# A change to a kernel

A Trainium2 kernel in raw Bass. Each change is traced through the code before it is run; then its result is given, and at the end why.

## The inputs

From the reference program:

~~~python
D_MODEL = 1024
BATCH = 1
SEQ = 512
DEPTH = 2
HEAD_DIM = 64
N_GROUP_HEADS = 4
GROUP_WIDTH = N_GROUP_HEADS * HEAD_DIM
MIX_WIDTH = 4 * GROUP_WIDTH
MLA_Q_RANK = 256
MLA_KV_RANK = 128
MLA_NOPE = 64
MLA_ROPE = 32
MLA_V = 64
SWA_KV_HEADS = 2
SWA_WINDOW = 128
IDX_HEADS = 8
IDX_DIM = 32
DSA_TOPK = 256
FOX_HEADS = 4
D_FF = 4 * D_MODEL
ROPE_THETA = 10000.0
Q_BLOCK = 128
EPS = 1e-6
IN_SPLITS = (
    MLA_Q_RANK, MLA_KV_RANK, MLA_ROPE,
    GROUP_WIDTH, SWA_KV_HEADS * HEAD_DIM, SWA_KV_HEADS * HEAD_DIM,
    GROUP_WIDTH, GROUP_WIDTH, GROUP_WIDTH, IDX_HEADS * IDX_DIM, IDX_DIM, IDX_HEADS,
    GROUP_WIDTH, GROUP_WIDTH, GROUP_WIDTH, FOX_HEADS,
)
IN_WIDTH = sum(IN_SPLITS)
DEPTH_2 = 1
HEADS_PER_GROUP = 8
ATTN_GROUPS = ((128, 1), (512, 4), (2048, 16))
N_GROUPS = len(ATTN_GROUPS)
N_ATTN_HEADS = N_GROUPS * HEADS_PER_GROUP
ATTN_WIDTH = HEADS_PER_GROUP * HEAD_DIM
QKV_WIDTH = N_GROUPS * 3 * ATTN_WIDTH
BLOCK = 128
POOL_WINDOWS = (2, 4, 8, 16)
def setup_inputs(seed=0):
    out = dict(first_inputs(seed))
    for name, value in second_inputs(seed + 1).items():
        if name != "x":
            out[name + "_2"] = value
    return out
def setup_inputs(seed=0):
    import zlib
    import numpy as np
    out = dict(_drawn_inputs(seed))
    spreads = {}
    factors = {'mla_q_norm': 8.0,
     'mla_kv_norm': 6.039,
     'swa_sinks': 8.0,
     'fox_b_f': 2.867,
     'norm_g_2': 3.683,
     'b_ada_2': 8.0,
     'pool_scale_2': 3.308}
    for name, (base, spread) in spreads.items():
        noise = np.random.default_rng([zlib.crc32(name.encode()), seed]).standard_normal(out[name].shape)
        drawn = base * np.exp(spread * noise) if base else spread * noise
        out[name] = __import__('jax').numpy.asarray(drawn.astype(out[name].dtype))
    for name, factor in factors.items():
        out[name] = (out[name] * factor).astype(out[name].dtype)
    return out
~~~

## The kernel

This version passes the check below. Parts that the changes do not touch are left out, as marked.

~~~python
from contextlib import ExitStack
import itertools
import math
import numpy as np
import concourse.bass as bass
from concourse import mybir
F32 = mybir.dt.float32
F32R = mybir.dt.float32r
BF16 = mybir.dt.bfloat16
ALU = mybir.AluOpType
ACT = mybir.ActivationFunctionType
AX = mybir.AxisListType
P = 128
D_MODEL = 1024
SEQ = 512
DEPTH = 2
TT = SEQ // P
KT = D_MODEL // P
D_FF = 4 * D_MODEL
# ... lines 20 to 39 left out
HALF_K = KT // 2
# ... lines 41 to 44 left out
PROJ_JOBS = 6
OUT_JOB = PROJ_JOBS
FFN_JOB = OUT_JOB + 2
FFN_GROUPS = 4
UP_JOBS = 2
# ... lines 50 to 61 stand in the diff
    order = [("U", 0, n) for n in range(4)]
    for g in range(FFN_GROUPS):
        more = g + 1 < FFN_GROUPS
# ... lines 65 to 71 stand in the diff
FFN_AT = {piece: n for n, piece in enumerate(FFN_ORDER)}
LAYER_HALVES = 2 * len(FFN_ORDER)
LAYER_PRODUCTS = FFN_GROUPS * NP
LAYER_UPS = 4 * FFN_GROUPS
assert len(FFN_ORDER) % 2 == 0
# ... lines 77 to 90 left out
def number_turns():
    qk, pt, taker = {}, {}, []
    def add(places, key, who):
        places[key] = len(taker)
        taker.append(who)
# ... lines 96 to 122 left out
SIDE = ([("L",)] + [("U", t) for t in range(TT)] + [("K",)]
# ... lines 124 to 127 left out
def units(n):
    return {"L": ("st", "s"), "U": ("s", "s"), "K": ("st", "s"), "P": ("to", "t"), "F": ("s", ""), "M": ("s", "s")}[SIDE[n][0]]
def number_units(odd):
    at = {}
# ... lines 132 to 174 left out
    before = np.where(j > i, 0.0, NEG)
# ... lines 176 to 194 left out
COL_GP = COL_GA + D_MODEL
# ... lines 196 to 201 left out
UNIT0 = DEPTH * LAYER_UNITS
PIECE0 = DEPTH * LAYER_PIECES
TR0 = DEPTH * LAYER_TR
SM2_POOL = 0
SC0 = DEPTH * LAYER_SC
OV0 = DEPTH * LAYER_OV
# ... lines 208 to 256 left out
ROLES = ("B11", "B12", "B22", "B21", "T2")
def next_roles(at):
    return {"B11": at["B12"], "B12": at["B22"], "B22": at["B21"], "B21": at["T2"], "T2": at["B11"]}
def raw_places():
    orders, roles = [list(range(RAW_SLOTS))], []
    for l in range(DEPTH):
        s = orders[-1]
        at = dict(zip(ROLES, (MORE_RAW, s[0], s[1], s[2], s[3])))
        for g in range(FFN_GROUPS):
            roles.append(at)
            at = next_roles(at)
        at = roles[-1]
        orders.append([at["T2"], at["B12"], at["B11"], at["B21"]])
# ... lines 270 to 273 left out
def role_slot(l, g, role):
    return RAW_ROLES[FFN_GROUPS * l + g][role]
def up_slot(l, g, n):
    return RAW_ORDER[l][n] if g == 0 else role_slot(l, g - 1, ("T2", "B12", "T2", "B11")[n])
def product_slot(l, g, p):
    role = PRODUCTS[p][1]
    return role_slot(l, g, {"T3": "B12", "T1": "B11", "T4": "B21"}.get(role, role))
def ffn_loads(l):
    order = [("U", 0, n) for n in range(4)] + [("B", 0, role) for role in ROLES[:4]]
    for g in range(1, FFN_GROUPS):
        order += [("U", g, n) for n in range(4)] + [("B", g, role) for role in ROLES[:4]]
    return order
def load_slot(l, what):
    kind, g, n = what
    return up_slot(l, g, n) if kind == "U" else role_slot(l, g, n)
def count_loads():
    counts, at = [0] * (RAW_SLOTS + 1), {}
    def add(key, slot, parts=1):
        counts[slot] += 16 * parts
        at[key] = counts[slot]
    for l in range(DEPTH):
# ... lines 295 to 298 left out
    for c in range(TOTAL_PIECES - PIECE0):
        add((DEPTH, c), raw_slot(DEPTH, c))
# ... lines 301 to 307 left out
        self.eng, self.sem, self.n = eng, sem, 0
# ... lines 309 to 318 left out
        self.nc, self.at = nc, at
    def place(self, name, shape, dt=F32):
        t = self.nc.alloc_sbuf_tensor_at(name, shape, dt, offset=self.at)
        self.at += -(-(2 if dt == BF16 else 4) * math.prod(shape[1:]) // 32) * 32
        return t
    def align(self):
        self.at = -(-self.at // LINE) * LINE
def build(nc, A, out):
    ctx = ExitStack()
    with ctx:
        def sem(name):
            return ctx.enter_context(nc.semaphore(name))
# ... lines 331 to 352 left out
        c_col = base.place("c_col", [P, KT])
# ... lines 354 to 357 left out
        X = base.place("X", [P, TT, D_MODEL])
# ... lines 359 to 362 left out
        room = Room(nc, hT_at)
        h_hi, h_lo = room.place("h_hi", [P, KT, SEQ], F32R), room.place("h_lo", [P, KT, SEQ], F32R)
        free_at = room.at
        room = Room(nc, hT_at)
# ... lines 367 to 370 left out
        room = Room(nc, free_at)
# ... lines 372 to 407 left out
        room = Room(nc, xn_at)
        junk = room.place("junk", [P, TT, D_MODEL])
        def block_tile(where, name, dt):
            return where.place(name, [P, HALF_K, SEQ // 2], dt)
        room = Room(nc, free_at)
# ... lines 413 to 416 left out
        low_of["A11_kept"], low_of["S1"], low_of["S4"], low_of["A22"] = (
            block_tile(again_low, n, F32R) for n in ("a11_kept", "s1_low", "s4_low", "a22_low"))
        sum_of = {"A11": hidden[:, 0], "A21": hidden[:, 1], "S1": hidden[:, 1], "A12": hidden[:, 2], "S4": hidden[:, 2],
                  "A22": hidden[:, 3]}
        low_of["A12"] = block_tile(room, "a12_low", F32R)
        xn2_at = room.at
        high_of = {"A12": block_tile(room, "a12_high", F32R)}
        low_of["A11"] = block_tile(room, "a11_low", F32R)
        high_of["S2"] = block_tile(room, "s2_high", F32R)
        low_at = room.at
        low_of["S2"] = block_tile(room, "s2_low", F32R)
        s2_end = room.at
        sum_of["S2"] = block_tile(Room(nc, low_at), "s2_sum", F32)
        low_of["S3"] = block_tile(room, "s3_low", F32R)
        sum_of["S3"] = block_tile(Room(nc, s2_end), "s3_sum", F32)
        high_of["S3"] = block_tile(room, "s3_high", F32R)
        high_of["A11"] = high_of["S4"] = block_tile(room, "a11_high", F32R)
        high_of["S1"], high_of["A22"] = block_tile(room, "s1_high", F32R), block_tile(room, "a22_high", F32R)
# ... lines 435 to 444 stand in the diff
        room = Room(nc, xn2_at)
        xn2 = room.place("xn2", [P, TT, D_MODEL])
        h_full = room.place("h_full", [P, 2, SEQ])
        last_at = room.at
        room = Room(nc, free_at)
# ... lines 450 to 460 left out
        def again(at, name, dt=F32, shape=(P, 4, SEQ)):
# ... lines 462 to 472 left out
        room = Room(nc, last_at)
        gate_row, gain_row = room.place("gate_row", [P, D_MODEL]), room.place("gain_row", [P, D_MODEL])
# ... lines 475 to 513 left out
        sum_made = {n: sem(f"{n.lower()}_made") for n in ("T1", "T2", "T3", "T4", "S1", "S2", "S3", "S4")}
        act_high = {a: sem(f"{a.lower()}_high_ready") for a, _ in PRODUCTS}
        act_low = {a: sem(f"{a.lower()}_low_ready") for a, _ in PRODUCTS}
        squared, bank_summed, sum_taken, half_spent = (
            sem(n) for n in ("squared", "bank_summed", "sum_taken", "half_spent"))
        dve_step = sem("dve_step")
        b2_loaded, gain2_loaded = sem("b2_loaded"), sem("gain2_loaded")
        rel_ready, line_filled, line_ready, line_saved = (
            sem(n) for n in ("rel_ready", "line_filled", "line_ready", "line_saved"))
        skew_saved, bias_loaded = sem("skew_saved"), sem("bias_loaded")
        c_loaded, ada_loaded, ada_free, ada_ready = (sem(n) for n in ("c_loaded", "ada_loaded", "ada_free", "ada_ready"))
        mod_filled, mod_taken, scaled_ready = sem("mod_filled"), sem("mod_taken"), sem("scaled_ready")
        half_squared, xn2_ready = sem("half_squared"), sem("xn2_ready")
        x_added, gated, tail_rooted, left_ready = sem("x_added"), sem("gated"), sem("tail_rooted"), sem("left_ready")
        x_scaled, hot_loaded, pool_w_loaded = sem("x_scaled"), sem("hot_loaded"), sem("pool_w_loaded")
        mod_ready, full_ready, neg2_ready, prob2_ready = (
            sem(n) for n in ("mod_ready", "full_ready", "neg2_ready", "prob2_ready"))
        combine_max, combine_exp = sem("combine_max"), sem("combine_exp")
        even2_filled, odd2_filled, even2_taken, odd2_taken = (
# ... lines 533 to 537 left out
        def product_no(l, g, p):
            return l * LAYER_PRODUCTS + NP * g + p
        def blocks_upto(a, l, g):
            return (l * FFN_GROUPS + g) * (1 if a in WHOLE else 2)
        def piece_source(l, piece):
            kind, g, n = piece
            return raw_at(up_slot(l, g, n) if kind == "U" else product_slot(l, g, n))
        def wait_source(eng, l, piece, hh):
            kind, g, n = piece
            if kind == "U":
                eng.wait_ge(raw_loaded[up_slot(l, g, n)], LOADED[l, piece])
            elif PRODUCTS[n][1][0] == "T":
                eng.wait_ge(sum_made[PRODUCTS[n][1]], 2 * (l * FFN_GROUPS + g) + hh + 1)
            else:
                role = PRODUCTS[n][1]
# ... lines 553 to 555 left out
        def wait_up_split(eng, l, g, n, hh=1):
            eng.wait_ge(ups_low, 2 * (l * LAYER_UPS + 4 * g + n) + hh + 1)
        def wait_product_split(eng, l, g, p, hh=1):
# ... lines 559 to 561 left out
        def wait_taken(eng, l, g, p, r=1):
            eng.wait_ge(sum_taken, 2 * product_no(l, g, p) + r + 1)
        def wait_raw_free(sp, l, slot_c):
            g = FFN_GROUPS - 1
            if slot_c == 0:
                wait_product_split(sp, l, g, P_S2)
                sp.wait_ge(sum_made["T1"], 2 * (l * FFN_GROUPS + g) + 2)
                sp.wait_ge(sum_made["T4"], 2 * (l * FFN_GROUPS + g) + 2)
            else:
                wait_product_split(sp, l, g, (None, P_S3, P_S1, P_A22)[slot_c])
        def weights2(job, half):
            if job < U_JOB:
                g, s = B2_GROUPS[(job - QKV) // 3], (job - QKV) % 3
                w, c0, k0 = A["w_in_2"], COL_QKV + (3 * g + s) * D_ATTN, half * HALF_K
            elif job < BRANCH:
                c0 = {Z_JOB: COL_Z, U_JOB: COL_U, ZP_JOB: COL_ZP, GATE_JOBS: COL_GA, GATE_JOBS + 1: COL_GA + 512,
                      GATE_JOBS + 2: COL_GP, GATE_JOBS + 3: COL_GP + 512}[job]
                w, k0 = A["w_in_2"], half * HALF_K
            elif job < OUT2:
                w, c0, k0 = A["w_pool_br_2"] if half else A["w_attn_br_2"], 512 * (job - BRANCH), 0
            else:
                w, c0, k0 = A["w_out_2"], 512 * (job - OUT2), half * HALF_K
# ... lines 584 to 587 left out
        def second_params(sp):
            sp.wait_ge(tr_drained, TR0 + PAIR_CREDIT)
            column = lambda v: v.rearrange("(k p) -> p k", p=P)
            for dst, src in (
                (gain_row[:], A["final_norm"].unsqueeze(0).broadcast_to([P, D_MODEL])),
                (norm_col[:], column(A["norm_g_2"][0, :])),
                (mod_b[:], column(A["b_ada_2"][0, 0:2 * D_MODEL])),
                (gate_row[:], A["b_ada_2"][0:1, 2 * D_MODEL:3 * D_MODEL].broadcast_to([P, D_MODEL])),
                (pool_gain[:], column(A["pool_scale_2"][0, :])),
                (inv_count[:], c_count[:, :, :]),
            ):
                sp.dma_start(dst, src, allow_slow_non_contiguous=True).then_inc(b2_loaded, 16)
        def second_loads(sp):
            for job in range(OUT2 + 2):
                for half in range(2):
                    c = 2 * job + half
                    if c < RAW_SLOTS:
                        wait_raw_free(sp, DEPTH - 1, c)
                    else:
                        sp.wait_ge(low_ready, PIECE0 + c + 1)
                    s = raw_slot(DEPTH, c)
                    sp.dma_start(raw[:, s], weights2(job, half)).then_inc(raw_loaded[s], 16)
                if job == QKV + 1:
# ... lines 611 to 616 left out
                    sp.dma_start(pool_w, A["pool_w_2"][0].rearrange("g c e -> c g e")).then_inc(pool_w_loaded, 16)
                    sp.wait_ge(x_scaled, 1)
                    sp.dma_start(gain_row[:], A["final_g_2"].unsqueeze(0).broadcast_to([P, D_MODEL])
# ... lines 620 to 658 left out
        def second_scalar(act, last_piece):
            def ahead(job, half):
                c = 2 * (job + 1) + half
                s = raw_slot(DEPTH, c)
                if job + 1 < OUT2 + 1:
                    act.wait_ge(raw_loaded[s], LOADED[DEPTH, c])
# ... lines 665 to 670 left out
                else:
                    act.wait_ge(half_used, DEPTH * LAYER_JOBS + job + 1 - (2 if job >= OUT2 else 0))
                act.activation(w_hi[:, c % SPLIT_SLOTS], raw[:, s], ACT.Copy).then_inc(high_ready, 1)
            second_squares(act, 6, 8)
            act.wait_ge(var_ready, DEPTH + 1)
# ... lines 676 to 760 left out
            for j in range(2):
                at = slice(512 * j, 512 * j + 512)
                for t in range(TT):
                    act.wait_ge(x_added, TT * j + t + 1)
                    act.activation(xn2[:, t, at], X[:, t, at], ACT.Square, scale=D_MODEL ** -0.5,
                                   accum_out=halves[:, j, 0, t:t + 1]).then_inc(half_squared, 1)
                    if j:
                        if t:
                            left_half(t - 1)
                        act.wait_ge(var_ready, DEPTH + 1 + t + 1)
                        act.activation(std[:, t:t + 1], var[:, t:t + 1], ACT.Sqrt).then_inc(std_ready, 1)
            left_half(TT - 1)
        def second_vector(dve, step, root, normal_rows):
# ... lines 774 to 777 left out
            def scaled_row(t):
                dve.wait_ge(std_ready, DEPTH + 1 + t + 1)
# ... lines 780 to 785 left out
                dve.scalar_tensor_tensor(X[:, t, 512:D_MODEL], X[:, t, 512:D_MODEL], r, gain_row[:, 512:D_MODEL],
                                         ALU.mult, ALU.mult).then_inc(out_ready, 1)
            def gate_weights():
                for half in range(2):
                    c = 2 * (OUT2 + 1) + half
                    s = raw_slot(DEPTH, c)
                    dve.wait_ge(raw_loaded[s], LOADED[DEPTH, c])
                    gate = gate_row[:, 512:D_MODEL].unsqueeze(1).broadcast_to([P, HALF_K, 512])
# ... lines 794 to 800 left out
            dve.engine_nop().then_inc(var_ready, 1)
            dve.wait_ge(std_ready, DEPTH + 1)
# ... lines 803 to 938 left out
            dve.engine_nop().then_inc(split_ready, 1)
# ... lines 940 to 976 left out
        def second_tensor(pe, three, product, in_rows, in_columns, turn):
# ... lines 978 to 981 left out
            pe.wait_ge(ada_ready, 1)
            pe.wait_ge(bank_drained, UNIT0 + UNITS_CREDIT)
            for k in range(2 * KT):
                ins = pe.matmul(G[:, 1, k:k + 1], ada_sum[:, P * k:P * k + P], ones[:, 0:1], start=True, stop=True)
            ins.then_inc(mod_filled, 1)
            for n in range(2):
                at = slice(2 * D_MODEL + 512 * n, 2 * D_MODEL + 512 * n + 512)
                ins = pe.matmul(G[:, 2 + n, :], ones, ada_sum[:, at], start=True, stop=True)
# ... lines 990 to 1105 left out
        def head_rows(p, what, e, t):
# ... lines 1107 to 1109 left out
            if g == "A":
# ... lines 1111 to 1113 left out
        def head_width(p):
            return {"D": FOX_K, "A": MLA_QK, "C": P}[PAIRS[p][0]]
# ... lines 1116 to 1119 left out
        def score_scale(p):
            return (MLA_QK if PAIRS[p][0] == "A" else HD) ** -0.5
# ... lines 1122 to 1128 left out
        def mixed(g, n):
            return {"D": mixT_da, "A": mixT_da, "B": mixT_bc, "C": mixT_bc}[g][:, n + (2 if g in "AC" else 0), :]
# ... lines 1131 to 1139 left out
        def _(sp):
# ... lines 1141 to 1147 left out
            for l in range(DEPTH):
                number = l * LAYER_PIECES
                for c in range(FIRST_GROUP_PIECE):
# ... lines 1151 to 1155 left out
                    if job < PROJ_JOBS:
                        at = 0
                        for c0, c1 in PROJ_PARTS[job]:
                            sp.dma_start(raw[:, slot, :, at:at + c1 - c0], cols(A["w_in"], l, half, c0, c1)
                                         ).then_inc(raw_loaded[slot], 16)
                            at += c1 - c0
                    else:
                        n0 = 512 * (job - OUT_JOB)
                        sp.dma_start(raw[:, slot], cols(A["w_out"], l, half, n0, n0 + 512)
                                     ).then_inc(raw_loaded[slot], 16)
                    if c == 0 and l == 0:
                        for t in range(TT):
                            sp.dma_start(X[:, t, :], A["x"][0, P * t:P * t + P, :]).then_inc(x_loaded[t], 16)
# ... lines 1169 to 1172 left out
                    if c == 1 and l:
                        sp.wait_ge(tr_drained, l * LAYER_TR + PAIR_CREDIT)
                        sp.dma_start(gain1[:], A["norm1"][l].rearrange("(k p) -> p k", p=P), allow_slow_non_contiguous=True
                                     ).then_inc(gain1_loaded, 16)
                    if c == (1 if l else 3):
                        for dst, src in (
                            (gain2[:], A["norm2"][bass.ds(l, 1), :].rearrange("l (k p) -> p (l k)", p=P)),
                            (q_gain[:], A["mla_q_norm"][bass.ds(l, 1), :].rearrange("l (k p) -> p (l k)", p=P)),
                            (kv_gain[:], A["mla_kv_norm"][bass.ds(l, 1), :].rearrange("l (k p) -> p (l k)", p=P)),
                            (sinks[:], A["swa_sinks"][bass.ds(l, 1), :].broadcast_to([P, HEADS])),
                            (gate_bias[:], A["fox_b_f"][bass.ds(l, 1), :].broadcast_to([P, HEADS])),
                        ):
                            sp.dma_start(dst, src, allow_slow_non_contiguous=True).then_inc(params_loaded, 16)
                    if c == 3 and l == 0:
                        sp.dma_start(hot[0:NUM_BUCKETS + 1], c_hot[:, :, :]).then_inc(hot_loaded, 16)
                        sp.dma_start(rel_row[0:NUM_BUCKETS, :], A["rel_bias_2"]).then_inc(hot_loaded, 16)
                        sp.dma_start(c_col[:], A["c_2"][0, :].rearrange("(k p) -> p k", p=P),
                                     allow_slow_non_contiguous=True).then_inc(c_loaded, 16)
# ... lines 1191 to 1197 left out
                    if c == 7:
                        sp.dma_start(w_uq[:], A["mla_w_uq"][bass.ds(l, 1), :, :].rearrange("l (k p) n -> p (l k) n", p=P)
                                     ).then_inc(mla_w_loaded, 16)
                        sp.dma_start(w_ukv[:], A["mla_w_ukv"][bass.ds(l, 1), :, :].rearrange("l p n -> p (l n)")
                                     ).then_inc(mla_w_loaded, 16)
                def load_up(g, n):
                    j, half = n // 2, n % 2
                    kh = slice(half * HALF_K, (half + 1) * HALF_K)
                    n0 = D_MODEL * g + 512 * j
                    slot = up_slot(l, g, n)
                    sp.dma_start(raw_at(slot), A["w_up"][l].rearrange("(k p) n -> p k n", p=P)[:, kh, n0:n0 + 512]
                                 ).then_inc(raw_loaded[slot], 16)
                def load_down(g, role):
                    rows = D_MODEL * g + 512 * (role in ("B21", "B22"))
                    n0 = 512 * (role in ("B11", "B21"))
                    slot = role_slot(l, g, role)
                    sp.dma_start(raw_at(slot), A["w_down"][l, rows:rows + 512, n0:n0 + 512].rearrange("(k p) n -> p k n", p=P)
                                 ).then_inc(raw_loaded[slot], 16)
                def load_modulation(count):
# ... lines 1217 to 1248 stand in the diff
                    wait_up_split(sp, l, g, 0)
# ... lines 1250 to 1266 stand in the diff
            pool.sem_inc(low_ready, RAW_SLOTS)
            def split_low(l, number, c, n=512):
                pool.wait_ge(high_ready, number + 1)
                for k in range(0, HALF_K, 2):
                    part = slice(k, k + 2)
# ... lines 1272 to 1285 left out
            for l in range(DEPTH):
# ... lines 1287 to 1295 left out
                def up_low(g, n):
                    f = FFN_AT["U", g, n]
# ... lines 1298 to 1302 left out
                def weights_sum(g, name, minuend, place, t2_half):
                    for hh in range(2):
                        part = slice(2 * hh, 2 * hh + 2)
                        pool.wait_ge(sum_made["T2"], t2_half + hh + 1)
                        pool.tensor_tensor(raw_at(place)[:, part], raw_at(minuend)[:, part],
                                           raw_at(role_slot(l, g, "T2"))[:, part], ALU.subtract).then_inc(sum_made[name], 1)
                for g in range(FFN_GROUPS):
                    t2_half = 2 * (l * FFN_GROUPS + g)
# ... lines 1311 to 1313 left out
                    wait_product_split(pool, l, g, P_A11)
                    weights_sum(g, "T1", role_slot(l, g, "B22"), role_slot(l, g, "B11"), t2_half)
                    wait_product_split(pool, l, g, P_A12)
                    weights_sum(g, "T4", role_slot(l, g, "B21"), role_slot(l, g, "B21"), t2_half)
                    if g + 1 < FFN_GROUPS:
                        for n in range(4):
                            up_low(g + 1, n)
            with pool.Fori(0, (TOTAL_PIECES - PIECE0) // RAW_SLOTS) as i:
                for c in range(RAW_SLOTS):
                    split_low(DEPTH, i * RAW_SLOTS + (PIECE0 + c), c)
        @block.scalar
        def _(act):
            def split_high(l, c, jobs_before, n=512):
                s = raw_slot(l, c)
                act.wait_ge(raw_loaded[s], LOADED[l, c])
                if l and c < 2:
                    wait_summed(act, l - 1, FFN_GROUPS - 1, (P_S4, P_A22)[c])
# ... lines 1331 to 1335 left out
            def square_sum(t, first=0, end=D_MODEL, to=sumsq):
# ... lines 1337 to 1345 left out
            act.dma_start(gain1[:], A["norm1"][0].rearrange("(k p) -> p k", p=P), allow_slow_non_contiguous=True
# ... lines 1347 to 1353 left out
            for l in range(DEPTH):
# ... lines 1355 to 1357 left out
                def ahead(job, half):
                    if job == OUT_JOB + 1:
                        weight_high(half)
                        return
                    split_high(l, 2 * (job + 1) + half, jobs + (job + 1), A_W if job == JOB_IDX else 512)
                def weight_half(f, hh):
                    part = slice(2 * hh, 2 * hh + 2)
                    wait_source(act, l, FFN_ORDER[f], hh)
                    if f < 2:
                        if f:
                            act.wait_ge(bank_filled, unit + TT * FFN_JOB)
                        else:
                            act.wait_ge(half_used, jobs + FFN_JOB)
                    else:
                        kind, g, n = FFN_ORDER[f - 2]
                        if kind == "P" and hh == 0:
                            act.wait_ge(half_spent, product_no(l, g, n) + 1)
                        elif kind == "P":
                            wait_summed(act, l, g, n)
                        elif n % 2 == 0:
                            act.wait_ge(half_used, jobs + FFN_JOB + UP_JOBS * g + n // 2 + 1)
                        else:
                            act.wait_ge(bank_filled, unit + TT * (FFN_JOB + UP_JOBS * g + n // 2 + 1))
                    act.activation(w_hi[:, f % SPLIT_SLOTS, part], piece_source(l, FFN_ORDER[f])[:, part], ACT.Copy
                                   ).then_inc(ffn_high, 1)
                def weight_high(f):
                    for hh in range(2):
                        weight_half(f, hh)
# ... lines 1386 to 1436 left out
                def start(n):
# ... lines 1438 to 1448 left out
                    elif kind == "U":
# ... lines 1450 to 1494 left out
                else:
                    high_T(gain1, tr + TR_NORM1, 0, HALF_K)
                    last_piece()
                    wait_taken(act, l - 1, FFN_GROUPS - 1, P_A22)
                    for t in range(TT):
                        high_T(gain1, tr + TR_NORM1, HALF_K + t, HALF_K + t + 1)
                        ins = square_sum(t, 512, D_MODEL)
# ... lines 1502 to 1581 left out
                def up_tile(g, j, t):
                    no = TT * (FFN_JOB + UP_JOBS * g + j) + t + 1
                    act.wait_ge(bank_filled, unit + no)
                    tile = hidden[:, 2 * j:2 * j + 2, t, :]
                    act.activation(tile, G[:, t, :].rearrange("p (h n) -> p h n", h=2), ACT.Relu).then_inc(bank_drained, 1)
                    act.wait_ge(bank_drained, unit + no + UNITS_CREDIT)
                    act.activation(tile, tile, ACT.Square).then_inc(squared, 1)
                def block_high(g, a, hh=None):
                    part = slice(0, HALF_K) if hh is None else slice(2 * hh, 2 * hh + 2)
                    if a[0] == "S":
                        act.wait_ge(sum_made[a], blocks_upto(a, l, g) + (hh or 0) + 1)
                    else:
                        tiles = TT * (2 * (l * FFN_GROUPS + g) + (a != "A11"))
                        act.wait_ge(squared, tiles + (HALF_K if hh is None else 2 * hh + 2))
                    if a == "S4":
                        wait_summed(act, l, g, P_A11)
                    if a == "A11" and g:
                        wait_summed(act, l, g - 1, P_S4)
                    act.activation(high_of[a][:, part], sum_of[a][:, part], ACT.Copy).then_inc(act_high[a], 1)
                def products_high(g):
                    at = lambda p: FFN_AT["P", g, p]
                    more, last = g + 1 < FFN_GROUPS, l == DEPTH - 1
# ... lines 1604 to 1631 stand in the diff
                    weight_high(at(P_A22))
# ... lines 1633 to 1639 stand in the diff
                    if last:
                        act.activation(std[:], inv_square[:], ACT.Sqrt).then_inc(tables_warm, 1)
                        act.wait_ge(tables_warm, 2)
                        second_squares(act, 4, 6)
                    else:
                        wait_taken(act, l, g, P_S4)
# ... lines 1646 to 1649 left out
                def first_blocks_high(g):
                    for a in ("A11", "S3"):
                        for hh in range(2):
                            block_high(g, a, hh)
                def second_blocks_high(g):
                    weight_high(FFN_AT["P", g, P_A11])
                    for t in range(2):
                        up_tile(g, 1, t)
                    block_high(g, "A12", 0)
                    up_tile(g, 1, 2)
                    block_high(g, "S2", 0)
                weight_high(FFN_AT["U", 0, 2])
                for t in range(TT):
                    up_tile(0, 0, t)
                weight_high(FFN_AT["U", 0, 3])
                first_blocks_high(0)
                second_blocks_high(0)
                for g in range(FFN_GROUPS):
                    products_high(g)
                def last_piece(l=l):
                    split_high(l + 1, 1, 0, 512 if l == DEPTH - 1 else IDX_W)
            second_scalar(act, last_piece)
        @block.vector
        def _(dve):
# ... lines 1674 to 1684 left out
            def mean_squares(norm_no):
# ... lines 1686 to 1688 left out
                return dve.tensor_scalar(var[:], sumsq[:], 1.0 / D_MODEL, EPS, ALU.mult, ALU.add)
# ... lines 1690 to 1718 left out
            for l in range(DEPTH):
# ... lines 1720 to 1730 left out
                dve.engine_nop().then_inc(rstd_ready, 1)
# ... lines 1732 to 1745 left out
                def top_rounds(count=None):
# ... lines 1747 to 1751 left out
                    for r in itertools.islice(rounds, count):
                        top_round(1 + r // ROUNDS, r % ROUNDS)
                        if r % ROUNDS == ROUNDS - 1:
                            mark(1 + r // ROUNDS)
                            if r // ROUNDS:
                                dve.engine_nop().then_inc(heads_ready, 1)
# ... lines 1758 to 1769 left out
                def latent_scales():
# ... lines 1771 to 1774 left out
                    dve.engine_nop().then_inc(m_rstd_ready, 1)
# ... lines 1776 to 1789 left out
                def chores(n, output):
                    if n < NS and SIDE[n][0] == "U":
# ... lines 1792 to 1794 left out
                    if n == AT["K",] - 1:
                        stored(JOB_B)
                        rotate(rows_b[:, :, 0:384].rearrange("p t (h d) -> p t h d", h=6), rope64, 6, 32)
                        dve.engine_nop().then_inc(window_ready, 1)
# ... lines 1799 to 1817 left out
                def start(n):
# ... lines 1819 to 1834 left out
                    elif kind == "U":
# ... lines 1836 to 1885 left out
                for n in range(AT["M",]):
                    if n and "t" in units(n - 1)[0]:
                        take_more(n - 1)
                    if n == AT["U", 0]:
# ... lines 1890 to 1900 left out
                dve.engine_nop().then_inc(heads_ready, 1)
# ... lines 1902 to 1966 left out
                step.restart()
                last = l == DEPTH - 1
                ada_parts = iter(range(ADA_PARTS))
                def add_modulation(count):
                    if not last:
                        return
# ... lines 1973 to 1979 stand in the diff
                def wait_made(name, g, hh):
                    dve.wait_ge(sum_made[name], blocks_upto(name, l, g) + hh + 1)
                def block_sum(g, name, first, second, op, hh):
                    part = slice(0, HALF_K) if hh is None else slice(2 * hh, 2 * hh + 2)
                    return dve.tensor_tensor(sum_of[name][:, part], sum_of[first][:, part], sum_of[second][:, part], op)
                def sum_s3(g, hh):
                    squares_ready(g, 0, hh)
                    block_sum(g, "S3", "A11", "A21", ALU.subtract, hh).then_inc(sum_made["S3"], 1)
                def sums_s1_s2(g, hh):
                    squares_ready(g, 1, hh)
                    step.done(block_sum(g, "S1", "A21", "A22", ALU.add, hh))
                    ins = block_sum(g, "S2", "S1", "A11", ALU.subtract, hh)
                    ins.then_inc(sum_made["S2"], 1)
                    if hh:
                        dve.engine_nop().then_inc(sum_made["S1"], 1)
                def sum_s4(g):
                    wait_made("S2", g, 1)
                    dve.wait_ge(act_low["A12"], blocks_upto("A12", l, g) + 2)
                    block_sum(g, "S4", "A12", "S2", ALU.subtract, None).then_inc(sum_made["S4"], 1)
                    dve.wait_ge(sum_made["S4"], l * FFN_GROUPS + g + 1)
                def block_low(g, a, hh=None):
                    part = slice(0, HALF_K) if hh is None else slice(2 * hh, 2 * hh + 2)
                    dve.wait_ge(act_high[a], blocks_upto(a, l, g) + (hh or 0) + 1)
                    dve.tensor_tensor(low_of[a][:, part], sum_of[a][:, part], high_of[a][:, part].bitcast(F32), ALU.subtract
                                      ).then_inc(act_low[a], 1)
                def weight_low(g, p, hh):
                    f = FFN_AT["P", g, p]
                    part = slice(2 * hh, 2 * hh + 2)
                    dve.wait_ge(ffn_high, l * LAYER_HALVES + 2 * f + hh + 1)
                    dve.tensor_tensor(w_lo[:, f % SPLIT_SLOTS, part], raw_at(product_slot(l, g, p))[:, part],
                                      w_hi[:, f % SPLIT_SLOTS, part].bitcast(F32), ALU.subtract).then_inc(downs_low, 1)
                def sum_t3(g):
                    wait_loaded(dve, l, g, "B12")
                    wait_loaded(dve, l, g, "B22")
                    to, other = (raw_at(role_slot(l, g, role)) for role in ("B12", "B22"))
                    for hh in range(2):
                        part = slice(2 * hh, 2 * hh + 2)
                        dve.tensor_tensor(to[:, part], other[:, part], to[:, part], ALU.subtract).then_inc(sum_made["T3"], 1)
                def sum_t2(g):
                    wait_loaded(dve, l, g, "B11")
                    wait_up_split(dve, l, g, 3)
                    to, a, b = (raw_at(role_slot(l, g, role)) for role in ("T2", "B12", "B11"))
                    for hh in range(2):
                        part = slice(2 * hh, 2 * hh + 2)
                        dve.wait_ge(sum_made["T3"], 2 * (l * FFN_GROUPS + g) + hh + 1)
                        dve.tensor_tensor(to[:, part], a[:, part], b[:, part], ALU.add).then_inc(sum_made["T2"], 1)
                def take_sum(g, p, r):
                    tokens, half, before = GOES_TO[p]
                    wait_summed(dve, l, g, p, r)
                    if before is not None:
                        wait_taken(dve, l, g, before, r)
# ... lines 2031 to 2037 stand in the diff
                        wait_taken(dve, l, g, p, r)
                        dve.tensor_tensor(xn2[:, t, at], X[:, t, at], gain_row[:, at], ALU.mult).then_inc(scaled_ready, 1)
                def before_products(g):
                    weight_low(g, P_A11, 0)
                    weight_low(g, P_A11, 1)
                    sums_s1_s2(g, 0)
                    block_low(g, "A12", 0)
                def group(g):
                    more = g + 1 < FFN_GROUPS
# ... lines 2047 to 2105 stand in the diff
                        for hh in range(2):
                            block_low(g, a, hh)
# ... lines 2108 to 2122 stand in the diff
                step.restart()
            second_vector(dve, step, inverse_root, normal_rows)
        @block.tensor
        def _(pe):
            def three(dst, a_hi, a_lo, b_hi, b_lo, first, last, more=False):
                pe.matmul(dst, a_hi, b_hi, start=first, stop=False, skip_group_check=more)
                pe.matmul(dst, a_hi, b_lo, start=False, stop=False, skip_group_check=more)
                return pe.matmul(dst, a_lo, b_hi, start=False, stop=last, skip_group_check=more)
            def product(unit, number, operands, n=512, inputs_ready=None, between=None, hosted=None, tile_ready=None):
                for half in range(2):
# ... lines 2133 to 2136 left out
                    order = [(n % TT, n // TT) if by_k else (n // HALF_K, n % HALF_K) for n in range(TT * HALF_K)]
                    for pos, (t, kk) in enumerate(order):
# ... lines 2139 to 2188 left out
            for l in range(DEPTH):
# ... lines 2190 to 2240 left out
                def start(n):
# ... lines 2242 to 2260 left out
                    elif kind == "U":
# ... lines 2262 to 2320 left out
                else:
                    for k in range(HALF_K):
                        wait_taken(pe, l - 1, FFN_GROUPS - 1, P_S4 if k < 2 else P_A22, 1 if k < 2 else k - 2)
                        turn_rows(tr + TR_NORM1, x_columns, k, k + 1)
                product(unit + TT * JOB_IDX, number + 2 * JOB_IDX, in_rows(h_hi, h_lo, IDX_W), IDX_W,
                        tile_ready=lambda k: pe.wait_ge(tr_drained, tr + (TR_NORM1 + k + 1 + PAIR_CREDIT)),
                        hosted=half_turned(tr + TR_NORM1, lambda: wait_taken(pe, l - 1, FFN_GROUPS - 1, P_A22) if l else None))
# ... lines 2328 to 2426 left out
                def up_half(g, n):
# ... lines 2428 to 2431 left out
                    order = [(n % TT, n // TT) if first else (n // HALF_K, n % HALF_K) for n in range(TT * HALF_K)]
# ... lines 2433 to 2481 left out
def kernel(**inputs):
# ... lines 2483 to 2492 left out
    for i, (shape, dtype) in enumerate(_OUTS):
        dt = _mybir.dt.from_np(_np.dtype(dtype))
        outs.append(nc.dram_tensor(f"out_{i}_dram", shape, dt, kind="ExternalOutput").ap())
# ... lines 2496 to 2499 left out
~~~

## The check

Each version is built for the chip and then run in the instruction-level simulator with its race detector on. The run must end, and the outputs must be finite and agree with the reference within bounds. A version can fail by a data race, a semaphore race, a deadlock, NaN or inf, wrong values, a read of memory that it has not written, or a refusal by the build. The simulator fills memory that was never written with NaN and refuses most reads of bytes that still belong to an earlier tile.

## Change 1, to the kernel above

~~~diff
--- before.py
+++ after.py
@@ -50,12 +50,12 @@
 LAYER_JOBS = FFN_JOB + FFN_GROUPS * UP_JOBS
 LAYER_UNITS = TT * LAYER_JOBS
 LAYER_PIECES = 2 * FFN_JOB
-PRODUCTS = (("A11", "B11"), ("A12", "B21"), ("S2", "T2"), ("S3", "T3"), ("S1", "T1"), ("S4", "B22"), ("A22", "T4"))
+PRODUCTS = (("A11", "B11"), ("A12", "B21"), ("S2", "T2"), ("S1", "T1"), ("S3", "T3"), ("S4", "B22"), ("A22", "T4"))
 NP = len(PRODUCTS)
-P_A11, P_A12, P_S2, P_S3, P_S1, P_S4, P_A22 = range(NP)
-LONG_BANK = (True, False, True, True, False, False, True)
-READ_BEFORE = (P_A22, P_S4, P_A11, P_S2, P_A12, P_S1, P_S3)
-GOES_TO = ((0, 1, None), (0, 1, P_A11), (0, 0, None), (1, 0, None), (1, 0, P_S3), (0, 0, P_S2), (1, 1, None))
+P_A11, P_A12, P_S2, P_S1, P_S3, P_S4, P_A22 = range(NP)
+LONG_BANK = (True, False, True, False, True, False, True)
+READ_BEFORE = (P_A22, P_S4, P_A11, P_A12, P_S2, P_S1, P_S3)
+GOES_TO = ((0, 1, None), (0, 1, P_A11), (0, 0, None), (1, 0, None), (1, 0, P_S1), (0, 0, P_S2), (1, 1, None))
 CONTINUES = (P_S2, P_S3, P_A22, P_S4)
 WHOLE = ("S1", "S4", "A22")
 def ffn_pieces():
@@ -65,7 +65,7 @@
         for p in range(NP):
             order.append(("P", g, p))
             if more:
-                order += {P_S3: [("U", g + 1, 0)], P_S1: [("U", g + 1, 1)],
+                order += {P_S3: [("U", g + 1, 0)], P_S4: [("U", g + 1, 1)],
                           P_A22: [("U", g + 1, 2), ("U", g + 1, 3)]}.get(p, [])
     return order
 FFN_ORDER = ffn_pieces()
@@ -435,10 +435,11 @@
         raw_more = room.place("raw_more", [P, HALF_K, 512])
         ffn_end = room.at
         junk_left = Room(nc, ffn_end).place("junk_left", [P, TT, 512])
-        w_ada = room.place("w_ada", [P, D_MODEL])
+        w_ada = [room.place("w_ada0", [P, D_MODEL])]
         room.align()
         ada_sum = room.place("ada_sum", [P, 3 * D_MODEL])
         ada_end = room.at
+        w_ada.append(room.place("w_ada1", [P, D_MODEL]))
         relu = Room(nc, hidden_at).place("relu", [P, 2, SEQ])
         def raw_at(slot):
             return raw_more[:] if slot == MORE_RAW else raw[:, slot]
@@ -1217,32 +1218,32 @@
                     if l < DEPTH - 1:
                         return
                     for n in itertools.islice(ada_parts, count):
-                        sp.wait_ge(ada_free, n + 1)
                         k, at = n // 3, D_MODEL * (n % 3)
-                        sp.dma_start(w_ada[:], A["w_ada_2"][0, P * k:P * k + P, at:at + D_MODEL]).then_inc(ada_loaded, 16)
+                        if n >= 2:
+                            sp.wait_ge(ada_free, n - 1)
+                        sp.dma_start(w_ada[n % 2][:], A["w_ada_2"][0, P * k:P * k + P, at:at + D_MODEL]).then_inc(ada_loaded, 16)
                 ada_parts = iter(range(ADA_PARTS))
                 for n in range(4):
                     slot_free(number + FIRST_GROUP_PIECE + n + 1)
                     load_up(0, n)
                 sp.wait_ge(mix_split, (l + 1) * KT)
                 load_down(0, "B11")
-                load_modulation(1)
+                load_modulation(2)
                 wait_up_split(sp, l, 0, 0)
                 load_down(0, "B12")
                 wait_up_split(sp, l, 0, 1)
                 load_down(0, "B22")
-                if l == DEPTH - 1:
-                    second_params(sp)
                 load_modulation(2)
                 wait_up_split(sp, l, 0, 2)
                 load_down(0, "B21")
-                load_modulation(4)
+                load_modulation(3)
                 for g in range(1, FFN_GROUPS):
                     sums = 2 * (l * FFN_GROUPS + g)
                     wait_product_split(sp, l, g - 1, P_S2)
                     sp.wait_ge(sum_made["T1"], sums)
                     sp.wait_ge(sum_made["T4"], sums)
                     load_up(g, 0)
+                    load_modulation(1)
                     wait_product_split(sp, l, g - 1, P_S3)
                     load_up(g, 1)
                     load_modulation(1)
@@ -1250,17 +1251,21 @@
                     load_up(g, 2)
                     wait_product_split(sp, l, g - 1, P_S1)
                     load_up(g, 3)
-                    load_modulation(3)
-                    wait_up_split(sp, l, g, 1)
-                    load_down(g, "B11")
                     wait_product_split(sp, l, g - 1, P_S4)
                     load_down(g, "B12")
                     load_modulation(1)
+                    wait_up_split(sp, l, g, 1)
+                    load_down(g, "B11")
+                    load_modulation(1)
                     wait_product_split(sp, l, g - 1, P_A22)
                     load_down(g, "B22")
+                    load_modulation(1)
                     wait_up_split(sp, l, g, 2)
                     load_down(g, "B21")
                     load_modulation(1)
+                if l == DEPTH - 1:
+                    sp.wait_ge(ada_ready, 1)
+                    second_params(sp)
             second_loads(sp)
         @block.gpsimd
         def _(pool):
@@ -1604,28 +1609,29 @@
                     up_tile(g, 1, 3)
                     weight_half(at(P_A12), 0)
                     block_high(g, "A12", 1)
+                    block_high(g, "S2", 1)
                     weight_half(at(P_A12), 1)
-                    block_high(g, "S2", 1)
                     weight_high(at(P_S2))
+                    block_high(g, "S1")
+                    weight_high(at(P_S1))
                     block_high(g, "A22")
-                    block_high(g, "S1")
-                    weight_high(at(P_S3))
+                    weight_half(at(P_S3), 0)
                     block_high(g, "S4")
+                    weight_half(at(P_S3), 1)
                     if more:
                         up = lambda n: FFN_AT["U", g + 1, n]
                         weight_high(up(0))
-                        weight_high(at(P_S1))
+                        weight_high(at(P_S4))
                         weight_high(up(1))
-                        weight_high(at(P_S4))
-                        for t in range(TT):
+                        weight_high(at(P_A22))
+                        for t in range(3):
                             up_tile(g + 1, 0, t)
-                        weight_high(at(P_A22))
                         weight_high(up(2))
+                        up_tile(g + 1, 0, 3)
                         first_blocks_high(g + 1)
                         weight_high(up(3))
                         second_blocks_high(g + 1)
                         return
-                    weight_high(at(P_S1))
                     if last:
                         second_squares(act, 0, 2)
                     weight_high(at(P_S4))
@@ -1633,7 +1639,7 @@
                     if last:
                         second_squares(act, 2, 4)
                     else:
-                        wait_taken(act, l, g, P_S1)
+                        wait_taken(act, l, g, P_S3)
                         for t in (2, 3):
                             left_square(t)
                     split_high(l + 1, 0, 0, 512 if last else IDX_W)
@@ -1973,7 +1979,7 @@
                     for n in itertools.islice(ada_parts, count):
                         k, at = n // 3, slice(D_MODEL * (n % 3), D_MODEL * (n % 3) + D_MODEL)
                         dve.wait_ge(ada_loaded, 16 * (n + 1))
-                        dve.scalar_tensor_tensor(ada_sum[:, at], w_ada[:], c_col[:, k:k + 1], ada_sum[:, at], ALU.mult,
+                        dve.scalar_tensor_tensor(ada_sum[:, at], w_ada[n % 2][:], c_col[:, k:k + 1], ada_sum[:, at], ALU.mult,
                                                  ALU.add).then_inc(ada_free if n < ADA_PARTS - 1 else ada_ready, 1)
                 def squares_ready(g, j, hh):
                     dve.wait_ge(squared, TT * (2 * (l * FFN_GROUPS + g) + j) + 2 * hh + 2)
@@ -2031,7 +2037,7 @@
                     t, at = 2 * tokens + r, slice(512 * half, 512 * half + 512)
                     dve.scalar_tensor_tensor(X[:, t, at], S[:, 2 * LONG_BANK[p] + r, :], inv_square[:, t:t + 1], X[:, t, at],
                                              ALU.mult, ALU.add).then_inc(sum_taken, 1)
-                    if last and g == FFN_GROUPS - 1 and p in (P_A12, P_S1, P_S4, P_A22):
+                    if last and g == FFN_GROUPS - 1 and p in (P_A12, P_S3, P_S4, P_A22):
                         if p == P_A12 and r == 0:
                             dve.wait_ge(b2_loaded, 6 * 16)
                             wait_summed(dve, l, g, p)
@@ -2047,59 +2053,51 @@
                     sums_s1_s2(g, 1)
                     weight_low(g, P_A12, 0)
                     block_low(g, "A12", 1)
+                    sum_s4(g)
+                    block_low(g, "S2", 0)
+                    block_low(g, "S2", 1)
                     weight_low(g, P_A12, 1)
+                    weight_low(g, P_S2, 0)
                     take_sum(g, P_A11, 0)
-                    sum_s4(g)
+                    weight_low(g, P_S2, 1)
                     take_sum(g, P_A11, 1)
-                    block_low(g, "S2", 0)
-                    weight_low(g, P_S2, 0)
-                    block_low(g, "S2", 1)
-                    weight_low(g, P_S2, 1)
+                    block_low(g, "S1")
+                    weight_low(g, P_S1, 0)
                     take_sum(g, P_A12, 0)
+                    weight_low(g, P_S1, 1)
+                    take_sum(g, P_A12, 1)
+                    take_sum(g, P_S2, 0)
+                    take_sum(g, P_S2, 1)
                     weight_low(g, P_S3, 0)
-                    take_sum(g, P_A12, 1)
                     weight_low(g, P_S3, 1)
+                    block_low(g, "S4")
                     block_low(g, "A22")
                     if more:
                         add_modulation(1)
-                    block_low(g, "S1")
-                    block_low(g, "S4")
-                    take_sum(g, P_S2, 0)
-                    if not more:
-                        weight_low(g, P_S1, 0)
-                    take_sum(g, P_S2, 1)
-                    if not more:
-                        weight_low(g, P_S1, 1)
+                    take_sum(g, P_S1, 0)
+                    take_sum(g, P_S1, 1)
+                    weight_low(g, P_S4, 0)
                     take_sum(g, P_S3, 0)
-                    weight_low(g, P_S4 if not more else P_S1, 0)
                     take_sum(g, P_S3, 1)
-                    weight_low(g, P_S4 if not more else P_S1, 1)
+                    weight_low(g, P_S4, 1)
                     if more:
-                        add_modulation(3)
-                        weight_low(g, P_S4, 0)
-                    take_sum(g, P_S1, 0)
-                    if not more:
-                        weight_low(g, P_A22, 0)
-                    take_sum(g, P_S1, 1)
-                    if not more:
-                        weight_low(g, P_A22, 1)
-                    if more:
-                        weight_low(g, P_S4, 1)
-                        add_modulation(1)
-                        for hh in range(2):
-                            sum_s3(g + 1, hh)
-                        for hh in range(2):
-                            weight_low(g, P_A22, hh)
+                        add_modulation(2)
+                    weight_low(g, P_A22, 0)
+                    weight_low(g, P_A22, 1)
                     take_sum(g, P_S4, 0)
                     take_sum(g, P_S4, 1)
                     if more:
+                        add_modulation(1)
+                        sum_s3(g + 1, 0)
+                        sum_t3(g + 1)
+                        sum_s3(g + 1, 1)
+                        add_modulation(1)
                         first_blocks_low(g + 1)
                     take_sum(g, P_A22, 0)
                     take_sum(g, P_A22, 1)
                     if more:
+                        sum_t2(g + 1)
                         add_modulation(1)
-                        sum_t3(g + 1)
-                        sum_t2(g + 1)
                         before_products(g + 1)
                 def first_blocks_low(g):
                     for a in ("A11", "S3"):
@@ -2108,15 +2106,14 @@
                 if last:
                     dve.wait_ge(c_loaded, 16)
                     step.done(dve.memset(ada_sum[:], 0.0))
-                    dve.engine_nop().then_inc(ada_free, 1)
-                add_modulation(1)
+                add_modulation(2)
                 sum_t3(0)
                 add_modulation(2)
                 sum_s3(0, 0)
                 sum_s3(0, 1)
                 first_blocks_low(0)
                 sum_t2(0)
-                add_modulation(3)
+                add_modulation(2)
                 before_products(0)
                 for g in range(FFN_GROUPS):
                     group(g)
~~~

### Trace

1. The diff, hunk by hunk.
- PRODUCTS and its tables: S1 moves ahead of S3; LONG_BANK, READ_BEFORE and GOES_TO are rewritten (PSUM `S` banks, `sum_taken`).
- `ffn_pieces`: U(g+1,1) now follows S4 (w_hi/w_lo slots).
- Placement: `w_ada` becomes two [P,1024] tiles, the second after `ada_end`.
- SP: `load_modulation` alternates tiles, waits `ada_free >= n - 1` for n >= 2, still increments `ada_loaded`; its counts move; B12/B11 load order swaps; `second_params` moves to the end behind `ada_ready`.
- ACT: the order of splits and up tiles; `wait_taken` P_S1 becomes P_S3.
- DVE: `w_ada[n % 2]`; the final scaling after S3; the group order; the opening increment of `ada_free` is removed.

2. Do the sums still add up? The long bank runs A11, S2, S3, A22, so it holds P1, P1+P6, then +P7, then +P4. The short bank runs A12, S1, S4. CONTINUES names S2, S3, A22 and S4, so S1 starts the short bank afresh and S4 adds to it. Tokens 1 half 0 get S1's P5, then S3's long sum; formerly the same two in the other order. Values agree.

3. Is each bank taken before it is rewritten? READ_BEFORE by index gives A11←A22, A12←S4, S2←A11, S1←A12, S3←S2, S4←S1, A22←S3. Each is the previous user of that bank. DVE takes go A11, A12, S2, S1, S3, S4, A22, two each, which matches `2 * product_no(l, g, p) + r + 1`. `GOES_TO` orders S3 after S1, and the final scaling moves to S3, now the last addition to tokens 1 half 0. That closes the taking order.

4. Split order. For a group with a successor the pieces are A12, S2, S1, S3, U0, S4, U1, A22, U2, U3, A11'. ACT issues exactly those. DVE `weight_low` goes A12, S2, S1, S3, S4, A22, then A11' in `before_products`, so the `downs_low` count stays in product order. The layer has 4 + 28 + 12 = 44 pieces; S4 and A22 remain its last two, so `(P_S4, P_A22)[c]` still fits.

5. Can in-place tiles be spoiled? `s2_sum` and `s2_low` both start at `low_at`. `sum_s4` reads sum S2 and is issued before `block_low(g, "S2", 0)`. It also waits `act_low["A12"]`, since S4 lies over A12 in `hidden[:, 2]`. `sum_s3(g + 1, 0)` overwrites `s3_low`; `squares_ready` needs the up product, whose U1 half comes after S3 in the piece order. The Trainium skill's TensorE page says matmuls complete in program order. The PE loop over pieces is not printed, but the tables name that order.

6. Raw slots. For g+1, B12 is the slot of B22(g), loaded after S4's split; B11 is the slot of U1, loaded after `wait_up_split(sp, l, g, 1)`. The two slots differ, so swapping the loads leaves each slot's LOADED count unchanged. U3 still waits for S1's split, which now comes earlier.

7. Can modulation deadlock? SP offers 2+2+3 = 7 parts and then 6 per later group, 25 in all; `ADA_PARTS` by `n // 3` over 8 k-tiles is 24, and `islice` caps it. DVE takes 2+2+2 = 6 and then 1+2+1+1+1 = 6 in each of three groups, 24. Tracing waits: part 6 needs `ada_free` 5, reached before group 0; part 7 needs 6, part 8 needs 7 (DVE's first part in group 0). Part 9 needs 8 and part 10 needs 9, reached by the pair after S4's split. Part 11 needs 10, given after S4's take; B22 is issued before it, so `sum_t3` can proceed. Part 12 needs 11, given after `sum_t3`. The next groups shift by 6. No cycle appears.

8. `second_params` waits `ada_ready`, incremented at n = 23 in group 2, before group 3's take of A12 waits `b2_loaded` for 96. SP's remaining waits before it concern splits and sums (T1, T4) of group 2, ups of group 3 and `ada_free`, all reached without that take. Whether anything else sits at `ada_end`, where `w_ada1` now lies, is in left-out lines; no fault is claimed.

9. Is a tile overwritten while read? Part n writes `w_ada[n % 2]` after `ada_free >= n - 1`, which means parts 0 to n-2 have been consumed. For n = 2 that is 1, for n = 23 it is 22. Part n-2 is the tile's previous user, so the write side is closed. The removed `engine_nop` credit matches the shifted count.

10. Is a tile read only after it landed? DVE waits `dve.wait_ge(ada_loaded, 16 * (n + 1))`. In the old code SP's part n waited `ada_free >= n + 1`, so one modulation DMA was in flight at a time and 16(n+1) could only mean part n. Now parts 0 and 1 go out back to back through `load_modulation(2)`, with no wait between (n < 2). Both do `.then_inc(ada_loaded, 16)`. DVE's first wait is for 16.

11. Does the shared SP queue order the two? The Trainium skill's DMA page says completion is not FIFO per issuing engine. It warns that with two DMAs in flight on one semaphore a wait can pass before the earlier one has fully landed, because the later one's engine completions fill the count; it asks for one semaphore per in-flight slot. Here 16 may be, for instance, 15 increments of part 0 and 1 of part 1, while some of `w_ada[0]` is still unwritten. No other wait protects DVE's read: `c_loaded` concerns `c_col` only.

12. Does it recur? Part 2 needs only `ada_free >= 1`, so it can be in flight beside part 1 while DVE waits for 32. Part 8 needs 7 while part 7 may be landing, and DVE then waits for 128 = 16·8. The overlap holds to the end. By contrast, printed loads in flight together use separate semaphores (`raw_loaded[slot]`, `x_loaded[t]`) or, as for `b2_loaded`, a wait for the full 96.

13. Weighing. The reorder of products, banks, splits and loads closes, and no deadlock was found. The double-buffered modulation load leaves one semaphore serving two unordered DMAs with a wait at an intermediate value. It is present from parts 0 and 1, on every schedule. The forecast is a semaphore race on `ada_loaded`; the accompanying hazard on `w_ada[0]` follows from the same wait. The remaining doubt is whether the detector treats two DMAs of one SP queue as ordered.

Verdict before the run: it fails with a semaphore race (chance of passing: 17 in 100).

### Result

The version failed with a semaphore race.

~~~text
SemaphoreRace: DVE (I-5758) waits for semaphore $198 ada_loaded >= 16, which can be met by SP (I-417) (incremented it to 16) and also by SP (I-418) (incremented it to 32): on hardware the wait may pass after either.
~~~

## Trying a fix

Step 10 found this fault: DVE's wait I-5758 for `ada_loaded` >= 16 is the wait for part 0; I-417 and I-418 are SP's loads of parts 0 and 1, whose increments total 32. Each `w_ada` tile needs its own semaphore and count.

~~~diff
--- before.py
+++ after.py
@@ -523,5 +523,6 @@
             sem(n) for n in ("rel_ready", "line_filled", "line_ready", "line_saved"))
         skew_saved, bias_loaded = sem("skew_saved"), sem("bias_loaded")
-        c_loaded, ada_loaded, ada_free, ada_ready = (sem(n) for n in ("c_loaded", "ada_loaded", "ada_free", "ada_ready"))
+        c_loaded, ada_free, ada_ready = (sem(n) for n in ("c_loaded", "ada_free", "ada_ready"))
+        ada_loaded = [sem(f"ada_loaded{n}") for n in range(2)]
         mod_filled, mod_taken, scaled_ready = sem("mod_filled"), sem("mod_taken"), sem("scaled_ready")
         half_squared, xn2_ready = sem("half_squared"), sem("xn2_ready")
@@ -1222,5 +1223,6 @@
                         if n >= 2:
                             sp.wait_ge(ada_free, n - 1)
-                        sp.dma_start(w_ada[n % 2][:], A["w_ada_2"][0, P * k:P * k + P, at:at + D_MODEL]).then_inc(ada_loaded, 16)
+                        sp.dma_start(w_ada[n % 2][:], A["w_ada_2"][0, P * k:P * k + P, at:at + D_MODEL]
+                                     ).then_inc(ada_loaded[n % 2], 16)
                 ada_parts = iter(range(ADA_PARTS))
                 for n in range(4):
@@ -1979,5 +1981,5 @@
                     for n in itertools.islice(ada_parts, count):
                         k, at = n // 3, slice(D_MODEL * (n % 3), D_MODEL * (n % 3) + D_MODEL)
-                        dve.wait_ge(ada_loaded, 16 * (n + 1))
+                        dve.wait_ge(ada_loaded[n % 2], 16 * (n // 2 + 1))
                         dve.scalar_tensor_tensor(ada_sum[:, at], w_ada[n % 2][:], c_col[:, k:k + 1], ada_sum[:, at], ALU.mult,
                                                  ALU.add).then_inc(ada_free if n < ADA_PARTS - 1 else ada_ready, 1)
~~~

Part n is the tile's load number n // 2 + 1, so the wait needs 16 times that. Part n + 2 waits for `ada_free` >= n + 1, given after DVE consumed part n, so no later increment can meet that wait. One more semaphore is needed; the number already in use is not printed in full. What else lies under `w_ada1`, and whether the reordered products hide a second race, rest on left-out lines. A pass is likelier than not. Chance of passing: 77 in 100.

The patched version passed the check.

The patched version passed, so the run bears out the separate counts; it was not run on a chip. The patch cures the fault and gives up nothing: both `w_ada` tiles, the overlap of their loads and the product reorder stay, at the cost of one more semaphore. The message names no tile, but its counts 16 and 32 are the first two increments of `ada_loaded`, which `load_modulation(2)` gives for parts 0 and 1. The doubts over left-out lines brought no failure.

## Why change 1 failed

The rule is in the Trainium skill's DMA page: completion is not FIFO per issuing engine, so a second in-flight DMA on one semaphore can fill the count early. Before the change, `sp.wait_ge(ada_free, n + 1)` with one opening credit held part n until n parts were consumed, so one load was in flight. A chip would be harmed too: DVE could read `w_ada[0]` before all of it landed. No chip was run.

The trace in hindsight. Steps 10 and 11 decided it, and both hold.

Recounted: SP offers 7 + 3·6 = 25 parts and DVE takes 6 + 3·6 = 24; the layer has 4 + 28 + 12 = 44 pieces; part 7's wait was 16·8 = 128; part 23 needs `ada_free` 22.

Step 5 rested on the unprinted PE loop, step 7 on an unprinted `ADA_PARTS`, step 8 left `ada_end` open, and step 12's contrast was broader than the print: `params_loaded`, `hot_loaded` and `mla_w_loaded` each count several loads, and their waits are left out.

The result settles step 13's doubt: the detector does not treat the two DMAs of one SP queue as ordered. The patched version keeps the reorder, the counts of parts and the placement, and it passed, so in the simulator those doubts close. No second fault was named.

To carry over. When a single-buffered DMA load is made double-buffered, check whether one semaphore now counts two DMAs in flight while the reader waits for an intermediate multiple of 16. If it does, and nothing orders the later load's increments after that wait or after the increments it counts, give each in-flight slot its own semaphore, even when one engine issues both loads. A wait for the total of all the loads in flight is safe on one semaphore.
